# A change to a kernel

A Trainium2 kernel in raw Bass. Each change is traced through the code before it is run; then its result is given, and at the end why.

## The inputs

From the reference program:

~~~python
D_MODEL = 1024
BATCH = 1
SEQ = 512
DEPTH = 2
N_MEM = 256
D_FF = 2816
EPS = 1e-6
ROPE_THETA = 10000.0
GLA_HEADS = 4
GLA_DK = 64
GLA_DV = 128
GLA_RANK = 16
GLA_TAU = 16.0
GLA_CHUNK = 64
GLA_WIDTH = GLA_HEADS * GLA_DV
S5_GROUP = 16
S5_WIDTH = D_MODEL - GLA_WIDTH
S5_GROUPS = S5_WIDTH // S5_GROUP
S5_STATE = 64
S5_DT_MIN = 0.001
S5_DT_MAX = 0.1
ATT_HEADS = 8
ATT_KV_HEADS = 2
ATT_HEAD_DIM = D_MODEL // ATT_HEADS
IDX_HEADS = 8
IDX_DIM = 64
TOPK_MAX = 256
Q_BLOCK = 128
XA_HEADS = 4
XA_HEAD_DIM = D_MODEL // XA_HEADS
N_EVEN = (DEPTH + 1) // 2
N_ODD = DEPTH // 2
EV_SIZES = (GLA_HEADS * GLA_DK, GLA_HEADS * GLA_DK, GLA_WIDTH, GLA_WIDTH, GLA_RANK, S5_WIDTH)
OD_SIZES = (ATT_HEADS * ATT_HEAD_DIM, ATT_KV_HEADS * ATT_HEAD_DIM, ATT_KV_HEADS * ATT_HEAD_DIM,
            IDX_HEADS * IDX_DIM, IDX_DIM, IDX_HEADS)
EV_IN = sum(EV_SIZES)
OD_IN = sum(OD_SIZES)
kernel_name = "hybrid_gla_s5_dsa_macaron_memxattn"
~~~

The reference program's inputs, by name, type and shape:

~~~text
x: float32 [1, 512, 1024]
mem: float32 [1, 256, 1024]
positions: int32 [1, 512]
ffn1_norm: float32 [2, 1024]
ffn1_w_gate: float32 [2, 1024, 2816]
ffn1_w_up: float32 [2, 1024, 2816]
ffn1_w_down: float32 [2, 2816, 1024]
mix_norm: float32 [2, 1024]
ev_w_in: float32 [1, 1024, 2064]
ev_w_out: float32 [1, 1024, 1024]
gla_w_alpha: float32 [1, 16, 256]
gla_b_alpha: float32 [1, 256]
gla_norm: float32 [1, 128]
s5_lambda_re: float32 [1, 32, 64]
s5_lambda_im: float32 [1, 32, 64]
s5_log_dt: float32 [1, 32]
s5_B_re: float32 [1, 32, 64, 16]
s5_B_im: float32 [1, 32, 64, 16]
s5_C_re: float32 [1, 32, 16, 64]
s5_C_im: float32 [1, 32, 16, 64]
s5_D: float32 [1, 32, 16]
s5_w_glu: float32 [1, 512, 512]
s5_b_glu: float32 [1, 512]
od_w_in: float32 [1, 1024, 2120]
od_w_out: float32 [1, 1024, 1024]
xa_norm: float32 [2, 1024]
mem_norm: float32 [1024]
xa_wq: float32 [2, 1024, 1024]
xa_wk: float32 [2, 1024, 1024]
xa_wv: float32 [2, 1024, 1024]
xa_wo: float32 [2, 1024, 1024]
ffn2_norm: float32 [2, 1024]
ffn2_w_gate: float32 [2, 1024, 2816]
ffn2_w_up: float32 [2, 1024, 2816]
ffn2_w_down: float32 [2, 2816, 1024]
final_norm: float32 [1024]
~~~

## The kernel

This version passes the check below. Parts that the changes do not touch are left out, as marked.

~~~python
from contextlib import ExitStack
import numpy as np
import concourse.bass as bass
from concourse import mybir
F32 = mybir.dt.float32
F32R = mybir.dt.float32r
I32 = mybir.dt.int32
ALU = mybir.AluOpType
ACT = mybir.ActivationFunctionType
AX = mybir.AxisListType
P = 128
T = 512
D = 1024
KC = D // P
MEM = 256
FF = 2816
FC = FF // P
# ... lines 18 to 42 left out
FFN_AT = [0, 125, 191, 315]
# ... lines 44 to 83 left out
def kv_free(l, t):
    if l and t == 0:
        return ("idx_acc", len(LOGITS))
    if l:
        return ("kv_out", 12 + t if t < 8 else 20 + (t - 8) // 2) if t < 8 or t % 2 == 0 else None
    return ("kv_out", t - 1) if 2 <= t < 8 else KV_FREE_0.get(t)
TAP_BANKS = [1, 0, 1]
WARM = 11
# ... lines 92 to 100 stand in the diff
SECOND_BANK = 1
HALF_T = T // 2
XQ_BASE, OD_BASE = [13, 36], 21
PAIRS = FFN_AT + XQ_AT + [EV_AT, OD_AT]
_SPLITS = [("n0", 8), ("h0", FC), ("n1", 8), ("y", 4), ("glu", 4), ("gla", 4), ("n2", 8), ("xa0", 8),
           ("n3", 8), ("h1", FC), ("n4", 8), ("h2", FC), ("n5", 8), ("att", 8), ("n6", 8), ("xa1", 8),
# ... lines 107 to 113 left out
LOGITS = [(qb, hd + e) for qb, hd in ((3, 0), (2, 0), (3, 2), (2, 2), (3, 4), (2, 4), (3, 6), (2, 6),
                                      (1, 0), (1, 2), (1, 4), (1, 6)) for e in range(2)]
LOGIT_TILES = range(3, 9)
# ... lines 117 to 156 left out
A_GAINED = 14 * T
# ... lines 158 to 161 left out
SEVEN_HELD = {"S1": 4, "S2": 6, "S4": 0, "S3": 2}
def seven_of(f, p):
    return SEVEN_BEFORE[f] + p - SEVEN[f]
def seven_at(f):
    return sorted(SEVEN).index(f)
def is_seven(b):
    return any(FFN_AT[f] + 2 * at <= b < FFN_AT[f] + 2 * FC for f, at in SEVEN.items())
def sevens_before(b):
    return sum(is_seven(x) for x in range(b))
def build_trunk(nc, xT, memT, pos, vecs, w_alpha, s5b, s5bt, s5c, blocks, mats, mask, rows, stream, out):
    with ExitStack() as ctx:
# ... lines 173 to 175 left out
        def S(name):
            if name not in sems:
                sems[name] = ctx.enter_context(nc.semaphore(name))
            return sems[name]
        ps = ctx.enter_context(nc.psum_tensor("ps", [P, 8, T], F32))
# ... lines 181 to 196 left out
        ones = sb("ones", [P, P])
# ... lines 198 to 237 left out
        def gain(n, k):
            return vec[:, V_GAIN + 8 * n + k:V_GAIN + 8 * n + k + 1]
# ... lines 240 to 252 left out
        def gate_up(p):
            g, u = (ps[:, BANKS[2 * (p % 2) + e], :] for e in range(2))
            return g[:, 0:HALF_T], g[:, HALF_T:T], u[:, 0:HALF_T], u[:, HALF_T:T]
        def kept(p, name):
            return {"c1": sq[:, p % 2, 0:HALF_T], "c5": sq[:, 0, HALF_T:T], "c2": sq[:, 1, HALF_T:T]}[name]
        second = ps[:, SECOND_BANK, 0:HALF_T]
        gained = ar[:, A_GAINED:A_GAINED + KC * T].rearrange("p (k t) -> p k t", k=KC)
        def quarter_of(i, j):
            return gained[:, 4 * (j - 1):4 * j, (i - 1) * HALF_T:i * HALF_T]
        token_sum = ps[:, 6:8, :].rearrange("p b (e t) -> p (b e) t", e=2)
        def held(f, name, part):
            at = SEVEN_HELD[name]
            return X[1 - NORM_TO[FFN_NORM[f]]][:, at:at + 2, part, :].rearrange("p a (e t) -> p a e t", e=2)
        def held_chunk(f, name, part, k):
            e = k % 2
            return X[1 - NORM_TO[FFN_NORM[f]]][:, SEVEN_HELD[name] + k // 2, part, e * HALF_T:(e + 1) * HALF_T]
        block = ctx.enter_context(nc.Block())
        @block.sync
        def _(sp):
# ... lines 272 to 295 left out
            def plain(first, end):
                n = (end - first) // 2
                with sp.Fori(0, n) as i:
                    for e in range(2):
                        for half in range(2):
                            reload(i * 2 + (first + e), (first + e) % 2, half)
                for b in range(first + 2 * n, end):
                    for half in range(2):
                        reload(b, b % 2, half)
            def seven(f, p):
                g, u, n = FFN_AT[f] + 2 * p, FFN_AT[f] + 2 * p + 1, 3 * (seven_of(f, p) - 1)
                again = p > SEVEN[f]
                sp.wait_ge(S("half_split"), g - 1)
                if again:
                    sp.wait_ge(S("w_sum"), n + 1)
                load(g, g % 2, 0)
                sp.wait_ge(S("half_split"), u - 1)
                load(u, u % 2, 0)
                if again:
                    sp.wait_ge(split_ready, g - 1)
                    sp.wait_ge(S("w_sum"), n + 2)
                else:
                    sp.wait_ge(split_ready, u - 1)
                load(u, u % 2, 1)
                sp.wait_ge(split_ready, u - 1 if again else g - 1)
                if again:
                    sp.wait_ge(S("w_sum"), n + 3)
                load(g, g % 2, 1)
            first = 2
            for f in sorted(SEVEN):
                plain(first, FFN_AT[f] + 2 * SEVEN[f])
                for p in range(SEVEN[f], FC + 1):
                    seven(f, p)
                first = FFN_AT[f] + 2 * FC + 2
            plain(first, N_BLOCKS)
# ... lines 331 to 334 left out
        def _(pool):
            def split(b, half):
# ... lines 337 to 343 left out
                if b in HIGH_ON_ACT:
                    pool.wait_ge(S("act_high"), 2 * HIGH_ON_ACT.index(b) + half + 1)
# ... lines 346 to 385 left out
            def seven_product(f, p):
                pool.wait_ge(S("silu"), FC * f + p + 1)
# ... lines 388 to 390 left out
            while b < N_BLOCKS:
                if is_seven(b):
                    f = max(g for g in SEVEN if FFN_AT[g] < b)
                    for p in range(SEVEN[f], FC):
                        if p - 2 >= SEVEN[f]:
# ... lines 396 to 408 left out
        def _(pe):
# ... lines 410 to 417 left out
            def mean_square(n):
                pe.wait_ge(*((S("ones_set"), 1) if n == 0 else (S("std_ready"), n)))
                def turn_over(count):
                    for _ in range(count):
                        pe.matmul(ps[:, 2, 0:P], ones[:], ones[:], start=True, stop=True)
                if n == 0:
                    pe.wait_ge(S("sq_added"), 8)
                    pe.matmul(ps[:, SSQ_BANK, :], ones[:], tg[:, 0, :], start=True, stop=True
                              ).then_inc(S("ssq_done"), 1)
                    return
                if n == 8:
# ... lines 429 to 431 left out
                    for tt in range(4):
                        pe.matmul(ps[:, MEAN_BANK + tt, 0:1], sq[:, 0, tt * P:(tt + 1) * P], ones[:, 0:1],
                                  start=True, stop=False)
                    turn_over(2)
                    for tt in range(4):
                        pe.wait_ge(S("sq_added"), 8 * n + 7 + tt // 2)
                        m = pe.matmul(ps[:, MEAN_BANK + tt, 0:1], tg[:, 0, tt * P:(tt + 1) * P], ones[:, 0:1],
# ... lines 439 to 466 left out
            def project(n, at, nt, x, free_sem, free_base, per, waits0, waits1, between=None, beside=None):
# ... lines 468 to 470 left out
                    pe.wait_ge(s, v)
                for k in range(KC):
                    if k == KC // 2 and n:
                        pe.wait_ge(split_ready, at + 2)
                    if n == 0 and k == 0:
# ... lines 476 to 482 stand in the diff
                                          start=(s == 0), stop=False)
                        pe.wait_ge(S("x_lo"), 1)
                        for t in range(2):
                            pe.matmul(ps[:, BANKS[t], :], W[:, t, 0, 0:P], X[x][:, 0, 1, :], start=False, stop=False)
                        continue
# ... lines 488 to 508 left out
                full, first = (nt - 4) // 4, 1
                if per == 2 and nt < 8:
                    for t in range(4, nt):
                        tile(at + t, ((at + t) % 2, BANKS[t % 4]), x, (free_sem, free_base + 1))
                    return
                if between is not None:
                    for t in range(4, 8):
                        free = [(S("gate_ready"), free_base + 1), (S("up_ready"), free_base + 1),
                                (free_sem, free_base + 2), (free_sem, free_base + 2)][t - 4]
# ... lines 518 to 524 stand in the diff
                            tile(i * 4 + (at + t), ((at + t) % 2, BANKS[t]), x, (free_sem, need))
                for t in range(4 + 4 * full, nt):
                    tile(at + t, ((at + t) % 2, BANKS[t % 4]), x, (free_sem, free_base + t - 3))
            def ffn(f):
                n, at = FFN_NORM[f], FFN_AT[f]
                x, xo = NORM_TO[n], 1 - NORM_TO[n]
                w0 = [(S("h_ready"), 8 * (n - 1) + (3 if f == 2 else 6))] if n else []
                w1 = [(S("h_ready"), 8 * n)] if n else []
                project(n, at, 2 * SEVEN.get(f, FC), x, S("hid_done"), FC * f, 2, w0, w1,
                        (lambda: memory_norm(f // 2)) if f % 2 == 0 else None)
                if f in SEVEN:
                    for p in range(SEVEN[f], FC):
                        seven(f, p)
                dn = at + 2 * FC
                order = DOWN_FIRST_SEVEN if f in SEVEN else DOWN_FIRST
                def down_k(slot, d4, b, nn, start, stop):
                    at = order.index(nn) if start else nn
# ... lines 542 to 545 left out
                def down(b, slot, d4, lo, first):
                    pe.wait_ge(S("half_split"), b + 1)
                    pe.wait_ge(S("x_lo"), lo)
                    for i, nn in enumerate(order if first else range(8)):
# ... lines 550 to 552 left out
                        if first and nn == 0:
                            pe.wait_ge(S("std_ready"), n + 1)
                        if first and nn == 1 and f not in SEVEN:
                            pe.wait_ge(S("hid_done"), FC * (f + 1))
                        if first and nn == 1 and f in SEVEN:
                            pe.wait_ge(S("gate_ready"), FC * (f + 1) - 1)
                        if first and nn == 7 and f in SEVEN:
                            pe.wait_ge(S("gate_ready"), FC * (f + 1))
                        m = down_k(slot, d4, b, nn, first, False)
# ... lines 562 to 565 left out
                with pe.Fori(1, 5) as i:
# ... lines 567 to 580 left out
            def seven(f, p):
                x, at = NORM_TO[FFN_NORM[f]], FFN_AT[f] + 2 * p
                q, n = seven_of(f, p), 4 * seven_at(f)
                c11, c21, c12, _ = gate_up(p)
                first = p == SEVEN[f]
                def tokens(i, j):
                    t = slice((i - 1) * HALF_T, i * HALF_T)
# ... lines 588 to 603 left out
                if first:
                    pe.wait_ge(S("s_lo"), n + 1)
                product(c12, "T1", summed("S1"), start=True).then_inc(S("m_done"), 1)
                pe.wait_ge(S("u_lo"), 3 * q + 2)
                pe.wait_ge(S("m_kept"), 3 * q + 1)
                if first:
                    pe.wait_ge(S("s_lo"), n + 2)
                product(c21, "T2", summed("S2")).then_inc(S("m_done"), 1)
                pe.wait_ge(split_ready, at + 1)
                pe.wait_ge(S("m_kept"), 3 * q + 2)
                if first:
                    pe.wait_ge(S("s_lo"), n + 3)
                product(c12, "B22", summed("S4"), stop=True).then_inc(S("half_done"), 1)
                pe.wait_ge(S("half_split"), at + 2)
                pe.wait_ge(S("m_kept"), 3 * q + 3)
                if first:
                    pe.wait_ge(S("s_lo"), n + 4)
                product(c21, "T3", summed("S3")).then_inc(S("block_done"), 1)
                pe.wait_ge(split_ready, at + 2)
                if not first:
# ... lines 624 to 652 left out
            def memory_norm(l):
                pe.wait_ge(S("msq_added"), 8 * l + 8)
                pe.matmul(ps[:, 1, 0:MEM], ones[:], std[:, MEM:T], start=True, stop=True).then_inc(S("mssq_done"), 1)
# ... lines 656 to 719 left out
            def gla():
# ... lines 721 to 766 left out
                def mean(hd):
# ... lines 768 to 772 left out
                    pe.matmul(ps[:, hd % 2, :], ones[:], sq[:, hd % 2, :], start=True, stop=True
# ... lines 774 to 903 left out
            def logit_pair(j):
                qb, first = LOGITS[2 * j]
                nk = (qb + 1) * P
                pe.wait_ge(S("rope_done"), first // 2 + 2)
                if j >= 1:
                    pe.wait_ge(S("idx_acc"), 2 * j)
                for e in range(2):
                    r = slice(64 * e, 64 * e + 64)
                    pe.matmul(ps[:, e, 0:nk], Pt[10 + first // 2][r, qb * P:(qb + 1) * P],
                              Pt[14][r, 0:nk], start=True, stop=True).then_inc(S("logit_mm"), 1)
            def odd_inputs():
                od_values()
                for u in range(OD_TILES):
                    def beside(k):
                        if u in LOGIT_TILES and k in LOGIT_CHUNKS:
                            logit_pair(2 * (u - LOGIT_TILES[0]) + LOGIT_CHUNKS.index(k))
# ... lines 920 to 925 left out
                    elif u == 1:
                        free = (S("std_ready"), 6)
                    elif u < 6:
# ... lines 929 to 933 left out
            def attention(fill):
                def scores(i):
                    g, qb = UNITS[i]
                    nk = (qb + 1) * P
                    pe.wait_ge(S("rope_done"), OD_ORDER.index(8 + g) + 1)
# ... lines 939 to 1083 left out
                pe.wait_ge(S("proj_out"), 13)
                gla_alpha()
                values(EV_V_AT, 0, T, EV_V_BANKS)
                values(EV_V_AT, 1, T, EV_V_BANKS, lambda: s5_outputs(3))
                for q in range(2, 4):
                    values(EV_V_AT, q, T, EV_V_BANKS)
# ... lines 1090 to 1096 stand in the diff
            even_inputs()
            gla()
            out_proj(0, OUT_CHUNKS, [X_LO_GLU + k + 1 for k in range(4)] + [X_LO_GLA + k + 1 for k in range(4)],
                     [(S("gla_o"), 2)], beside=lambda t: kv_tile(0, 11 + t) if t < 5 else None)
            cross(0, 2, [(S("h_ready"), 14)], [(S("h_ready"), 16)])
            out_proj(1, [(0, k) for k in range(KC)], [X_LO_XA[0] + max(k + 1, 4) for k in range(8)], [])
# ... lines 1103 to 1119 left out
        def _(act):
            step = [0]
            def chain(ins, wait=True):
                step[0] += 1
                ins.then_inc(S("act_step"), 1)
                if wait:
# ... lines 1126 to 1131 stand in the diff
                    act.wait_ge(S("ones_set"), 1)
                    act.activation(col[:, 0:1], ones[:, 0:1], ACT.Square)
                    act.wait_ge(S("vec_in"), 16)
                    for k in range(KC):
                        if k in X_PIECES:
                            act.wait_ge(S(f"x_in{k}"), 16)
                        hi(X[to][:, k, 0, :], h[:, k, :], 0, scale=gain(0, k))
                        if k < 4:
                            half, q = k // 2, k % 2
                            c = quarter(half, q)
                            act.wait_ge(S(f"{'raw' if q else 'piece'}1{'ab'[half]}"), 16)
                            act.activation(W[:, 1, 0, c], raw[:, 1, c], ACT.Copy).then_inc(S("piece_high"), 1)
# ... lines 1144 to 1149 stand in the diff
                    if between is not None:
                        between(k)
                    act.wait_ge(S("h_ready"), 8 * (n - 1) + k + 1)
                    if to is not None:
                        if n in (1, 4, 5) and k >= 4:
                            f = {1: 0, 4: 1, 5: 2}[n]
# ... lines 1156 to 1158 left out
                        hi(X[to][:, k, 0, :], h[:, k, :], 0, scale=gain(n, k))
                    act.wait_ge(S("sq_added"), 8 * n + k - 1)
                    if n == 8 and k == KC - 1:
                        for e in range(2):
                            act.wait_ge(S("h_ready"), 8 * (n - 1) + k + 1 + e)
                            c = slice(e * T // 2, (e + 1) * T // 2)
                            act.activation(sq[:, k % 2, c], h[:, k, c], ACT.Square).then_inc(S("sq_ready"), 1)
# ... lines 1166 to 1185 stand in the diff
                act.wait_ge(S("ssq_done"), n + 1)
                if n >= 1:
                    act.wait_ge(S("rstd_ready"), n)
                if n == 8:
                    act.activation(std[:, 0:4], ps[:, MEAN_BANK:MEAN_BANK + 4, 0], ACT.Sqrt, bias=epsc[:, 0:1]
                                   ).then_inc(S("std_ready"), 1)
                    act.activation(h[:, Y_POOL[1], :], h[:, Y_POOL[1], :], ACT.Copy, scale=gain(8, Y_POOL[1]))
                    act.wait_ge(S("rstd_rows"), 2)
                    act.activation(tu[:, 0, :], ps[:, Y_BANKS[1], :], ACT.Copy).then_inc(S("y_rows"), 1)
# ... lines 1195 to 1203 left out
            def ffn(f, beside=None, behind=None):
                at, xo = FFN_AT[f], 1 - NORM_TO[FFN_NORM[f]]
                def silu(i, s):
                    act.wait_ge(S("gate_ready"), i * 2 + (FC * f + s + 1))
                    act.activation(sg[:, s, :], tg[:, s, :], ACT.Silu).then_inc(S("silu"), 1)
                def table(q):
                    sl = q % 2
                    m, c, sn = kv[:, 4 * sl * T:(4 * sl + 1) * T], kv[:, (4 * sl + 2) * T:(4 * sl + 3) * T], \
                        kv[:, (4 * sl + 3) * T:(4 * sl + 4) * T]
                    act.wait_ge(S("s5_turn"), q + 1)
                    if q >= 2:
                        act.wait_ge(S(f"tab_out{sl}"), 16)
                    chain(act.activation(sn, m, ACT.Sin, scale=TWO_PI_BELOW))
                    chain(act.activation(m, m, ACT.Abs))
# ... lines 1218 to 1253 stand in the diff
                        act.wait_ge(S("block_done"), used)
                    ch = [6, 7, 4, 5][d4]
                    act.activation(X[xo][:, ch:ch + 1, 0, :], hid[:, d, :], ACT.Copy).then_inc(S("x_hi"), 1)
                if f in SEVEN:
                    act.wait_ge(S("m_done"), 3 * SEVEN_BEFORE[f + 1])
# ... lines 1259 to 1261 left out
                for s in range(1 if f in SEVEN else 0, 2):
                    silu(last, s)
# ... lines 1264 to 1266 left out
                if f == 1:
                    for d in range(4, 20):
                        part(slice(d, d + 1), d % 4, dn + d - 3)
                        if d in TABLES_BEHIND:
                            tables(TABLES_BEHIND.index(d))
                else:
                    with act.Fori(1, 5) as i:
# ... lines 1274 to 1279 left out
            def sums_high(f, names):
                for name in names:
                    i = 4 * seven_at(f) + ["S1", "S2", "S4", "S3"].index(name)
                    act.wait_ge(S("s_sum"), i + 1)
                    if name in ("S4", "S3"):
# ... lines 1285 to 1292 stand in the diff
                        act.wait_ge(*raw_sem(f, p, name))
                        src = raw_of(f, name)
                    else:
                        if name == "T3":
                            act.wait_ge(S("w_sum3"), q + 1)
                        else:
                            act.wait_ge(S("w_sum"), 3 * q + ("T1", "T2", "T4").index(name) + 1)
                        src = weight_sum(name)
                    if name in ("B11", "T1", "T2"):
                        if p > at:
                            act.wait_ge(S("m_done"), 3 * (q - 1) + ("B11", "T1", "T2").index(name) + 1)
# ... lines 1304 to 1306 left out
                    act.activation(unit(f, name, 0), src, ACT.Copy).then_inc(S("u_hi"), 1)
                def keep(p, name):
                    q, i = seven_of(f, p), ("c1", "c5", "c2").index(name)
                    c11, c21, c12, c22 = gate_up(p)
                    act.wait_ge(S("m_done"), 3 * q + i + 1)
                    before = 3 * (q - 1) + {"c2": 1, "c5": 2, "c1": 0}[name]
# ... lines 1313 to 1325 stand in the diff
                for name in ("T3", "B21"):
                    high(at, name)
                for p in range(at, FC):
                    high(p, "T4")
                    if p > at:
                        silu((p - 1) // 2, (p - 1) % 2)
# ... lines 1332 to 1340 left out
            def memory_squares(l):
                m = area(A_MEM, 4 * T).rearrange("p (k m) -> p k m", m=MEM)
                act.wait_ge(S(f"mem_in{l}"), 16)
                for k in range(KC):
                    if k >= 2:
                        act.wait_ge(S("msq_added"), 8 * l + k - 1)
                    act.activation(sq[:, k % 2, 0:MEM], m[:, k, :], ACT.Square).then_inc(S("msq_ready"), 1)
            def memory(l):
                act.wait_ge(S("mssq_done"), l + 1)
                act.wait_ge(S("rstd_ready"), [1, 5][l])
                act.activation(std[:, 0:MEM], ps[:, 1, 0:MEM], ACT.Sqrt, bias=epsc[:, 0:1]
                               ).then_inc(S("mstd"), 1)
            def memory_split(l):
# ... lines 1354 to 1356 left out
                for k in range(KC):
                    act.activation(memX[:, k, 0, :], m[:, k, :], ACT.Copy).then_inc(S("mem_hi"), 1)
            def kv_out(l, t):
                act.wait_ge(S("block_done"), kv_block(l, t) + 1)
                if t < 8:
                    act.activation(KT[:, t, :], ps[:, kv_bank(l, t), 0:MEM], ACT.Copy
                                   ).then_inc(S("kv_out"), 1)
                elif t % 2 == 1:
                    quarter = (t - 8) // 2
                    act.activation(VM[:, :, quarter * MEM:(quarter + 1) * MEM],
                                   ps[:, kv_bank(l, t), :].rearrange("p (m d) -> p m d", m=2), ACT.Copy
                                   ).then_inc(S("kv_out"), 1)
            def gla_log():
# ... lines 1370 to 1378 left out
                chain(act.activation(g, g, ACT.Exp, scale=-1.0))
                act.activation(g, g, ACT.Ln, bias=1.0).then_inc(S("g_ln"), 1)
            def gla_decay():
                for p in range(2):
# ... lines 1383 to 1386 left out
                    act.activation(tg[:, p, :], bc, ACT.Exp, scale=1.0 / GLA_TAU).then_inc(S("g_eb"), 1)
                    act.activation(area(A_KINV + p * T), bc, ACT.Exp, scale=-1.0 / GLA_TAU).then_inc(S("g_einv"), 1)
                    act.activation(col[:, p * 8:p * 8 + 8], bc.rearrange("p (c i) -> p c i", i=64)[:, :, 63],
                                   ACT.Exp, scale=1.0 / GLA_TAU).then_inc(S("g_decay"), 1)
                for p in range(2):
                    act.wait_ge(S("g_rel"), p + 1)
                    act.activation(tu[:, p, :], tu[:, p, :], ACT.Exp, scale=-1.0 / GLA_TAU).then_inc(S("g_eend"), 1)
            def gla():
# ... lines 1395 to 1401 left out
                def root(hd):
# ... lines 1403 to 1405 left out
                    act.activation(std[:], ps[:, hd % 2, :], ACT.Sqrt, bias=epsc[:, 0:1], scale=float(KC)
# ... lines 1407 to 1409 left out
                for p in range(2):
                    act.activation(kend_t[:, :, p, :], ps[:, 6 + p, :].rearrange("p (t f) -> p t f", t=4), ACT.Copy
# ... lines 1412 to 1436 left out
            def weights_high(b):
                s = b % 2
                for half in range(2):
# ... lines 1440 to 1442 left out
                    act.activation(W[:, s, 0, c], raw[:, s, c], ACT.Copy).then_inc(S("act_high"), 1)
# ... lines 1444 to 1446 left out
            def s5_constants():
                act.wait_ge(S("th_ready"), 1)
                act.activation(tiny[:, 6, :], tiny[:, 5, :], ACT.Abs).then_inc(S("th_abs"), 1)
                act.activation(tiny[:, 8, :], tiny[:, 5, :], ACT.Sin).then_inc(S("th_trig"), 1)
                act.wait_ge(S("th_abs"), 1)
                act.activation(tiny[:, 7, :], tiny[:, 6, :], ACT.Sin, scale=-1.0, bias=epsc[:, 1:2]
                               ).then_inc(S("th_trig"), 1)
# ... lines 1454 to 1467 left out
            def s5_weights():
                for i in range(3):
                    act.wait_ge(S("s5_tr"), i + 1)
                    for c in range(2):
                        act.activation(b_in(i, c), ps[:, 6 + c, :], ACT.Copy).then_inc(S("s5_w"), 1)
# ... lines 1473 to 1476 left out
            def s5():
# ... lines 1478 to 1492 left out
                for tt in range(4):
                    act.activation(val[:, tt, :], ps[:, EV_V_BANKS[tt], :], ACT.Copy,
                                   scale=col[:, 16 + tt:17 + tt]).then_inc(S("gla_v"), 1)
# ... lines 1496 to 1506 left out
            def tables(i):
# ... lines 1508 to 1511 left out
                act.activation(c, c, ACT.Sin, scale=-1.0, bias=epsc[:, 1:2]).then_inc(S("tab"), 1)
            def swap(u):
# ... lines 1514 to 1520 left out
                for at in range(0, P, 2 * n):
                    for lo, up in ((at, at + n), (at + n, at)):
                        m = act.activation(ps[lo:lo + n, 6 + i % 2, :], ps[up:up + n, b, :], ACT.Copy)
                m.then_inc(S("rope_s"), 1)
            def odd_inputs():
# ... lines 1526 to 1530 left out
                for u in range(OD_TILES):
# ... lines 1532 to 1537 left out
                    if u == 0:
                        act.wait_ge(S("rcol_ready"), 2)
                        for tt in range(4):
                            act.wait_ge(S("wi_ready"), tt + 1)
                            act.activation(od_val[:, tt, :], ps[:, BANKS[tt], 0:2 * P],
                                           ACT.Copy, scale=col[:, 16 + tt:17 + tt]).then_inc(S("od_v"), 1)
            def attention(fill):
# ... lines 1545 to 1554 left out
                def normalise(i):
# ... lines 1556 to 1558 left out
                    for j in range(4):
                        m = act.activation(pr[j], pr[j], ACT.Copy, scale=col[:, c + 12 + j:c + 13 + j])
                    m.then_inc(S("att_p"), 1)
                def copy(i, kc):
# ... lines 1563 to 1566 left out
                    act.activation(area(A_PT + kc * T), ps[:, 6 + nt % 2, :], ACT.Copy).then_inc(S("att_t"), 1)
# ... lines 1568 to 1592 left out
            def cross(l):
                def exps(hd):
                    pb, c = A_XP + (hd % 2) * 2 * T, 16 * (hd % 2)
                    act.wait_ge(S("xa_nm"), 4 * l + hd + 1)
                    for qb in range(QB):
                        e = act.activation(area(pb + qb * MEM, MEM),
                                           ps[:, XS_BANKS[hd % 2] + qb // 2, (qb % 2) * MEM:(qb % 2 + 1) * MEM],
                                           ACT.Exp, scale=XA_DIM ** -0.5, bias=col[:, c + 4 + qb:c + 5 + qb],
                                           accum_out=col[:, c + 8 + qb:c + 9 + qb])
                    e.then_inc(S("xa_p"), 1)
                def copies(hd):
                    for mc in range(2):
                        act.wait_ge(S("xa_tr"), 8 * l + 2 * hd + mc + 1)
                        act.activation(split_p(hd, mc, 0), ps[:, BANKS[2 + mc], :], ACT.Copy).then_inc(S("xa_t"), 1)
                def value(hd):
                    if hd == 2:
                        act.wait_ge(S("block_done"), XQ_AT[l] + 8)
                    act.activation(split_v(hd, 0), value_of(hd), ACT.Copy).then_inc(S("xv_hi"), 1)
# ... lines 1611 to 1672 left out
        def _(dve):
# ... lines 1674 to 1681 left out
            def norm(n, factor, mm_sem, mm_base, banks):
                to = NORM_TO[n] if n < 8 else None
                def lower(k):
# ... lines 1685 to 1687 left out
                    dve.scalar_tensor_tensor(X[to][:, k, 1, :], h[:, k, :], gain(n, k),
# ... lines 1689 to 1707 left out
                else:
                    for k in range(KC):
                        if mm_sem is not None and k < 7:
                            dve.wait_ge(mm_sem, mm_base[0] + k + 1)
                        elif mm_sem is not None:
# ... lines 1713 to 1731 left out
                            add_square(k - 1)
                    if n < 8:
                        lower(KC - 1)
                        add_square(KC - 1)
                if 0 < n < 8:
# ... lines 1737 to 1749 stand in the diff
                    return
                dve.reciprocal(rstd[:], std[:]).then_inc(S("rstd_ready"), 1)
                dve.wait_ge(S("rstd_ready"), n + 1)
            def token_add(f, name):
                n = seven_at(f)
                i = ["S1", "S2", "S4", "S3"].index(name)
                dve.wait_ge(S("gained"), 13 * n + (13 if name == "S3" else 12))
                if name in ("S2", "S4"):
                    dve.wait_ge(S("s_lo"), 4 * n + i)
                left, right = {"S1": (token_sum, quarter_of(2, 1)), "S2": (token_sum, quarter_of(1, 1)),
# ... lines 1760 to 1765 stand in the diff
                                  held(f, name, 0).bitcast(F32), ALU.subtract).then_inc(S("s_lo"), 1)
            def norm_after_ffn(n, f):
                norm(n, 0.5, S("down_out"), (7 * f, FFN_AT[f] + FFN_BLOCKS), DOWN_BANKS)
            def norm_after_out(n, o):
                norm(n, 1.0, None, (None, o), [BANKS[t % 4] for t in range(8)])
            def ffn(f, beside=None, behind=None):
                at, xo = FFN_AT[f], 1 - NORM_TO[FFN_NORM[f]]
                def gate(i, s):
                    dve.wait_ge(S("block_done"), i * 4 + (at + 2 * s + 1))
                    dve.tensor_tensor(tg[:, s, :], ps[:, BANKS[2 * s], :], rstd[:], ALU.mult
                                      ).then_inc(S("gate_ready"), 1)
                    dve.wait_ge(S("block_done"), i * 4 + (at + 2 * s + 2))
                    dve.tensor_tensor(tu[:, s, :], ps[:, BANKS[2 * s + 1], :], rstd[:], ALU.mult
                                      ).then_inc(S("up_ready"), 1)
                    dve.wait_ge(S("up_ready"), i * 2 + (FC * f + s + 1))
                    dve.wait_ge(S("silu"), i * 2 + (FC * f + s + 1))
                    j = i * 2 + s
                    dst = hid[:, j:j + 1, :] if isinstance(i, int) else hid[:, bass.ds(j, 1), :]
                    dve.tensor_tensor(dst, sg[:, s:s + 1, :], tu[:, s:s + 1, :], ALU.mult
                                      ).then_inc(S("hid_done"), 1)
                def part(d, d4, count):
                    ch = [6, 7, 4, 5][d4]
                    dve.wait_ge(S("x_hi"), count)
                    dve.tensor_tensor(X[xo][:, ch:ch + 1, 1, :], hid[:, d, :],
                                      X[xo][:, ch:ch + 1, 0, :].bitcast(F32), ALU.subtract
                                      ).then_inc(S("x_lo"), 1)
# ... lines 1792 to 1826 stand in the diff
                    for d in range(4):
                        low_part(d)
                    for s in range(2):
                        gate(last, s)
                dve.wait_ge(S("hid_done"), FC * (f + 1))
                if beside is not None:
                    beside()
                if f == 0:
                    steps = s5_all_weights()
                    for d in range(4, 20):
                        part(slice(d, d + 1), d % 4, base + d + 1)
                        if 5 <= d < 19:
                            next(steps)
                elif f == 1:
                    for d in range(4, 20):
                        low_part(d)
                        if d in TABLES_BEHIND:
                            tables(TABLES_BEHIND.index(d))
                else:
                    with dve.Fori(1, 5) as i:
# ... lines 1847 to 1852 left out
            def seven(f, gate, low_part):
                at = SEVEN[f]
                def add(p, name):
# ... lines 1856 to 1865 left out
                    elif name == "T2":
# ... lines 1867 to 1880 left out
                def join(p, name):
# ... lines 1882 to 1887 left out
                    elif name == "C22":
# ... lines 1889 to 1897 left out
                    dve.wait_ge(S("hid_done"), FC * f + p - 1)
                    dve.tensor_tensor(tu[:, s, :], ps[:, BANKS[2 * s + 1], :], rstd[:], ALU.mult
                                      ).then_inc(S("up_ready"), 1)
                def gate_out(p):
                    s = p % 2
# ... lines 1903 to 1914 stand in the diff
                add(at, "T4")
                low(at, "T2")
                gate((at - 1) // 2, (at - 1) % 2)
                for p in range(at, FC):
                    more = p + 1 < FC
# ... lines 1920 to 1935 left out
                    if not more:
                        dve.wait_ge(S("hid_done"), FC * f + 4)
                        low_part(0)
                        low_part(1)
                join(FC - 1, "C11")
                last, s = FC - 1, (FC - 1) % 2
                gate_out(last)
                dve.wait_ge(S("up_ready"), FC * (f + 1))
                dve.wait_ge(S("silu"), FC * (f + 1))
                dve.tensor_tensor(hid[:, last, :], sg[:, s, :], tu[:, s, :], ALU.mult).then_inc(S("hid_done"), 1)
                low_part(2)
                low_part(3)
# ... lines 1948 to 1965 left out
            def memory_sum(l):
                so_far = ps[:, 1, MEM:T]
                for k in range(KC):
                    dve.wait_ge(S("msq_ready"), 8 * l + k + 1)
                    if k == 0:
                        ins = dve.tensor_copy(so_far, sq[:, 0, 0:MEM])
                    else:
                        dve.wait_ge(S("msq_added"), 8 * l + k)
                        ins = dve.tensor_tensor(std[:, MEM:T] if k == KC - 1 else so_far, so_far,
                                                sq[:, k % 2, 0:MEM], ALU.add)
                    ins.then_inc(S("msq_added"), 1)
            def memory(l):
                m = area(A_MEM, 4 * T).rearrange("p (k m) -> p k m", m=MEM)
                dve.wait_ge(S("mstd"), l + 1)
                chain(dve.reciprocal(std[:, MEM:T], std[:, 0:MEM]))
                for k in range(KC):
                    g = vec[:, V_MEMG + k:V_MEMG + k + 1]
                    dve.scalar_tensor_tensor(m[:, k, :], m[:, k, :], g, std[:, MEM:T], ALU.mult, ALU.mult
                                             ).then_inc(S("mem_n"), 1)
                dve.wait_ge(S("mem_n"), 8 * l + 8)
# ... lines 1986 to 2008 left out
            def s5_constants():
# ... lines 2010 to 2067 left out
            def turns(q):
                if q == 0:
                    dve.wait_ge(S("time_in"), 16)
                time = area(A_TIME).rearrange("p (j k) -> p j k", j=4)
                ph = sc5[:, C_PH + 4 * q:C_PH + 4 * q + 4].unsqueeze(2).to_broadcast([P, 4, NK])
                pl = sc5[:, C_PL + 4 * q:C_PL + 4 * q + 4].unsqueeze(2).to_broadcast([P, 4, NK])
                a, b = (kv[:, (4 * (q % 2) + i) * T:(4 * (q % 2) + i + 1) * T].rearrange("p (j k) -> p j k", j=4)
                        for i in range(2))
                chain(dve.tensor_tensor(a, time, ph, ALU.mult))
                chain(dve.tensor_scalar(b, a, MAGIC, MAGIC, ALU.add, ALU.subtract))
                chain(dve.tensor_tensor(a, a, b, ALU.subtract))
                chain(dve.tensor_tensor(b, time, pl, ALU.mult))
                chain(dve.tensor_tensor(a, a, b, ALU.add))
                chain(dve.tensor_scalar(b, a, MAGIC, MAGIC, ALU.add, ALU.subtract))
                dve.tensor_tensor(a, a, b, ALU.subtract).then_inc(S("s5_turn"), 1)
# ... lines 2083 to 2340 left out
            def odd_inputs():
# ... lines 2342 to 2344 left out
                for u in range(OD_TILES):
                    first = 4 * (u + 1 - LOGIT_TILES[0])
                    if u + 1 in LOGIT_TILES:
                        add_logit(first)
                        add_logit(first + 1)
                    def later_pair():
                        add_logit(first + 2)
                        add_logit(first + 3)
# ... lines 2353 to 2359 left out
                    elif 8 <= u < 14:
# ... lines 2361 to 2460 left out
            dve.memset(ones[:], 1.0 / D).then_inc(S("ones_set"), 1)
            dve.wait_ge(S("ones_set"), 1)
            dve.tensor_copy(ones_r[:], ones[:]).then_inc(S("ones_set"), 1)
# ... lines 2464 to 2498 left out
            for k in range(KC - len(Y_POOL)):
                dve.scalar_tensor_tensor(h[:, k, :], h[:, k, :], gain(8, k), ps[:, Y_BANKS[0], :], ALU.mult, ALU.mult
# ... lines 2501 to 2507 left out
def lay_out(inp):
# ... lines 2509 to 2519 left out
    def ffn(name, l):
        gate, up = wide(a[f"{name}_w_gate"][l]), wide(a[f"{name}_w_up"][l])
        add(np.stack([gate, up], axis=1).reshape(2 * FC, P, KC, P))
        down = rows_of(a[f"{name}_w_down"][l], 1).reshape(FC, P, 8, P)
        down[0] = down[0][:, DOWN_FIRST_SEVEN if 2 * l + (name == "ffn2") in SEVEN else DOWN_FIRST]
        add(down)
    def memory(l):
        wv = a["xa_wv"][l]
        return list(wide(a["xa_wk"][l])) + [
            b for quarter in range(4) for b in rows_of(wv[:, quarter * MEM:(quarter + 1) * MEM], 4)]
# ... lines 2530 to 2536 left out
    region = {f"{kind}{t}": b for kind, each in (("k", memory(0)), ("g", glu), ("o", outs)) for t, b in enumerate(each)}
# ... lines 2538 to 2551 left out
    for b in memory(1):
# ... lines 2553 to 2604 left out
~~~

## The check

Each version is built for the chip and then run in the instruction-level simulator with its race detector on. The run must end, and the outputs must be finite and agree with the reference within bounds. A version can fail by a data race, a semaphore race, a deadlock, NaN or inf, wrong values, a read of memory that it has not written, or a refusal by the build. The simulator fills memory that was never written with NaN and refuses most reads of bytes that still belong to an earlier tile.

## Change 1, to the kernel above

~~~diff
--- before.py
+++ after.py
@@ -92,9 +92,9 @@
 X_PIECES = [0, 1, 2, 3, 4, 6]
 NORM_TO = [0, 1, 1, 1, 0, 1, 1, 1]
 FFN_NORM = [0, 3, 4, 7]
-CONSTANTS_AT, TABLES_AT = [0, 2, 3, 4, 5], 6
+CONSTANTS_AT, TABLES_AT = [1, 2, 3, 5, 6], 7
 OUT_NORM = [2, 3, 6, 7]
-SEVEN = {1: 3, 3: 3}
+SEVEN = {0: 12, 1: 3, 2: 6, 3: 3}
 TABLES_BEHIND = (10, 16)
 SEVEN_BEFORE = {f: sum(FC - at for g, at in SEVEN.items() if g < f) for f in range(5)}
 SUM_BANKS = {"T1": 6, "T2": 7, "T4": 0}
@@ -476,7 +476,7 @@
                         pe.wait_ge(S("x_hi"), 1)
                         for t in range(2):
                             for _ in range(3 * t):
-                                pe.matmul(ps[:, 7, 0:P], ones[:], ones[:], start=True, stop=True)
+                                pe.matmul(ps[:, 1, 0:P], ones[:], ones[:], start=True, stop=True)
                             pe.wait_ge(S("quarter"), t + 1)
                             for s in range(2):
                                 pe.matmul(ps[:, BANKS[t], :], W[:, t, s, 0:P], X[x][:, 0, 0, :],
@@ -518,7 +518,7 @@
                         tile(at + t, ((at + t) % 2, BANKS[t % 4]), x, free)
                     between()
                     first = 2
-                if full >= 1:
+                if full >= first:
                     with pe.Fori(first, 1 + full) as i:
                         for t in range(4):
                             need = (i * 2 + (t // 2 - 1) if per == 2 else i * 4 + (t - 3)) + free_base
@@ -1090,7 +1090,7 @@
             kv_at = [0]
             pe.wait_ge(S("ones_set"), 1)
             for _ in range(WARM):
-                pe.matmul(ps[:, 7, 0:P], ones[:], ones[:], start=True, stop=True)
+                pe.matmul(ps[:, 1, 0:P], ones[:], ones[:], start=True, stop=True)
             ffn(0)
             project(1, EV_AT, 4, 1, S("proj_out"), 0, 1,
                     [(S("h_ready"), 3)], [(S("h_ready"), 8)], beside=s5_beside)
@@ -1126,6 +1126,15 @@
                     act.wait_ge(S("act_step"), step[0])
             def hi(dst, src, count, **kw):
                 act.activation(dst, src, ACT.Copy, **kw).then_inc(S("x_hi"), 1)
+            def token_operands(n, k):
+                if k < 4:
+                    act.activation(gained[:, k, :], h[:, k, :], ACT.Copy, scale=gain(n, k)).then_inc(S("gained"), 1)
+                else:
+                    act.activation(gained[:, k, 0:HALF_T], h[:, k, 0:HALF_T], ACT.Copy, scale=gain(n, k)
+                                   ).then_inc(S("gained"), 1)
+                for c in {4: [] if n == 4 else [4], 5: [4, 5] if n == 4 else [5]}.get(k, [k] if k > 5 else []):
+                    act.activation(token_sum[:, c - 4, :], h[:, c, HALF_T:T], ACT.Copy, scale=gain(n, c)
+                                   ).then_inc(S("gained"), 1)
             def norm(n, between=None):
                 to = NORM_TO[n] if n < 8 else None
                 if n == 0:
@@ -1144,6 +1153,8 @@
                     for k in range(KC):
                         act.activation(area(k * T) if k else ps[:, SSQ_BANK, :], h[:, k, :], ACT.Square
                                        ).then_inc(S("sq_ready"), 1)
+                    for k in range(KC):
+                        token_operands(0, k)
                 if n == 8:
                     act.activation(tiny[:, 0, 0:1], epsc[:, 0:1], ACT.Sqrt)
                 for k in range(KC if n else 0):
@@ -1166,20 +1177,13 @@
                         continue
                     act.activation(sq[:, k % 2, :], h[:, k, :], ACT.Square).then_inc(S("sq_ready"), 1)
                     if n in FFN_NORM and FFN_NORM.index(n) in SEVEN:
-                        if k < 4:
-                            act.activation(gained[:, k, :], h[:, k, :], ACT.Copy, scale=gain(n, k)
-                                           ).then_inc(S("gained"), 1)
-                        else:
-                            act.activation(token_sum[:, k - 4, :], h[:, k, HALF_T:T], ACT.Copy, scale=gain(n, k)
-                                           ).then_inc(S("gained"), 1)
-                            act.activation(gained[:, k, 0:HALF_T], h[:, k, 0:HALF_T], ACT.Copy, scale=gain(n, k)
-                                           ).then_inc(S("gained"), 1)
+                        token_operands(n, k)
                 if n == 0:
                     act.wait_ge(S("eps_set"), 2)
                 if 0 < n < 8:
                     act.wait_ge(S("sq_added"), 8 * n + 8)
                     act.activation(X[1 - to][:, 0, 0, :], ps[:, SSQ_BANK, :], ACT.Copy).then_inc(S("ssq_hi"), 1)
-                if n in FFN_NORM and FFN_NORM.index(n) in SEVEN:
+                if n and n in FFN_NORM and FFN_NORM.index(n) in SEVEN:
                     sums_high(FFN_NORM.index(n), ("S1", "S2"))
                 if n == 8:
                     act.activation(h[:, Y_POOL[0], :], h[:, Y_POOL[0], :], ACT.Copy, scale=gain(8, Y_POOL[0]))
@@ -1218,36 +1222,10 @@
                     chain(act.activation(c, m, ACT.Sin, scale=-TWO_PI_BELOW, bias=epsc[:, 1:2]))
                     act.dma_start(s5_tables[q], kv[:, (4 * sl + 2) * T:(4 * sl + 4) * T]).then_inc(S(f"tab_out{sl}"), 16)
                 last = FC // 2 - 1
-                if f in SEVEN:
-                    seven(f, silu)
-                elif f == 0:
+                if f == 0:
                     act.dma_start(area(A_CRAW, 2 * T), s5c.rearrange("p c j o -> p (c j o)")).then_inc(S("s5c_in"), 16)
                     act.dma_start(area(A_BRAW, 2 * T), s5bt.rearrange("p c j o -> p (c j o)")).then_inc(S("b_raw"), 16)
-                    for i in range(last):
-                        for s in range(2):
-                            silu(i, s)
-                        if i == 0:
-                            memory_squares(0)
-                        if i == 1:
-                            memory(0)
-                        if i == CONSTANTS_AT[2]:
-                            s5_constants()
-                        if i >= TABLES_AT:
-                            table(i - TABLES_AT)
-                elif f == 2:
-                    for i in range(2):
-                        for s in range(2):
-                            silu(i, s)
-                        if i == 0:
-                            memory_squares(1)
-                    memory(1)
-                    with act.Fori(2, last) as i:
-                        for s in range(2):
-                            silu(i, s)
-                else:
-                    with act.Fori(0, last) as i:
-                        for s in range(2):
-                            silu(i, s)
+                seven(f, silu, table)
                 dn = at + 2 * FC
                 def part(d, d4, used):
                     if used is not None:
@@ -1285,8 +1263,17 @@
                         act.wait_ge(S("ssq_done"), FFN_NORM[f] + 1)
                     act.activation(held(f, name, 0), token_sum.rearrange("p (a e) t -> p a e t", e=2), ACT.Copy
                                    ).then_inc(S("s_hi"), 1)
-            def seven(f, silu):
+            def seven(f, silu, table):
                 at = SEVEN[f]
+                def aside(p):
+                    if f in (0, 2) and p == 1:
+                        memory_squares(f // 2)
+                    if f in (0, 2) and p == 3:
+                        memory(f // 2)
+                    if f == 0 and p == CONSTANTS_AT[2] + 1:
+                        s5_constants()
+                    if f == 0 and TABLES_AT <= p < TABLES_AT + 4:
+                        table(p - TABLES_AT)
                 def high(p, name):
                     q, b = seven_of(f, p), FFN_AT[f] + 2 * p
                     if name in ("B11", "B22", "B21"):
@@ -1313,13 +1300,18 @@
                     if before > 0:
                         act.wait_ge(S("m_joined"), before)
                     act.activation(kept(p, name), c12 if name == "c5" else c21, ACT.Copy).then_inc(S("m_kept"), 1)
-                sums_high(f, ("S4",))
-                silu(0, 0)
+                if f == 0:
+                    silu(0, 0)
+                    sums_high(f, ("S1", "S2", "S4"))
+                else:
+                    sums_high(f, ("S4",))
+                    silu(0, 0)
                 act.wait_ge(S("s_lo"), 4 * seven_at(f) + 3)
                 act.activation(token_sum, quarter_of(1, 1), ACT.Copy).then_inc(S("gained"), 1)
                 sums_high(f, ("S3",))
                 for p in range(1, at - 1):
                     silu(p // 2, p % 2)
+                    aside(p)
                 for name in ("B11", "T1", "T2", "B22"):
                     high(at, name)
                 silu((at - 1) // 2, (at - 1) % 2)
@@ -1737,13 +1729,8 @@
                     dve.wait_ge(S("ssq_hi"), n)
                     dve.tensor_tensor(X[1 - to][:, 0, 1, :], ps[:, SSQ_BANK, :], X[1 - to][:, 0, 0, :].bitcast(F32),
                                       ALU.subtract).then_inc(S("ssq_lo"), 1)
-                if n in FFN_NORM and FFN_NORM.index(n) in SEVEN:
-                    f = FFN_NORM.index(n)
-                    token_add(f, "S1")
-                    token_low(f, "S1")
-                    token_add(f, "S2")
-                    token_low(f, "S2")
-                    token_add(f, "S4")
+                if n and n in FFN_NORM and FFN_NORM.index(n) in SEVEN:
+                    first_sums(FFN_NORM.index(n))
                 dve.wait_ge(S("std_ready"), n + 1)
                 if n == 8:
                     dve.reciprocal(col[:, 0:4], std[:, 0:4]).then_inc(S("rstd_ready"), 1)
@@ -1760,6 +1747,12 @@
                                "S4": (quarter_of(1, 2), token_sum), "S3": (token_sum, quarter_of(2, 1))}[name]
                 dve.tensor_tensor(token_sum, left, right, ALU.add if name == "S1" else ALU.subtract
                                   ).then_inc(S("s_sum"), 1)
+            def first_sums(f):
+                token_add(f, "S1")
+                token_low(f, "S1")
+                token_add(f, "S2")
+                token_low(f, "S2")
+                token_add(f, "S4")
             def token_low(f, name):
                 dve.wait_ge(S("s_hi"), 4 * seven_at(f) + ["S1", "S2", "S4", "S3"].index(name) + 1)
                 dve.tensor_tensor(held(f, name, 1), token_sum.rearrange("p (a e) t -> p a e t", e=2),
@@ -1792,35 +1785,7 @@
                 def low_part(d):
                     part(slice(d, d + 1), d % 4, X_LO_HID[f] + d + 1)
                 last = FC // 2 - 1
-                if f in SEVEN:
-                    seven(f, gate, low_part)
-                elif f == 0:
-                    parts = s5_constants()
-                    for i in range(last):
-                        for s in range(2):
-                            gate(i, s)
-                        if i == 0:
-                            memory_sum(0)
-                        if i == 1:
-                            memory(0)
-                        if i in CONSTANTS_AT:
-                            next(parts)
-                        if i >= TABLES_AT:
-                            turns(i - TABLES_AT)
-                elif f == 2:
-                    for i in range(2):
-                        for s in range(2):
-                            gate(i, s)
-                        if i == 0:
-                            memory_sum(1)
-                    memory(1)
-                    with dve.Fori(2, last) as i:
-                        for s in range(2):
-                            gate(i, s)
-                else:
-                    with dve.Fori(0, last) as i:
-                        for s in range(2):
-                            gate(i, s)
+                seven(f, gate, low_part)
                 base = X_LO_HID[f]
                 if f not in SEVEN:
                     dve.wait_ge(S("hid_done"), FC * f + 4)
@@ -1903,12 +1868,26 @@
                     dve.wait_ge(S("m_joined"), 3 * seven_of(f, p) + 3)
                     dve.tensor_tensor(tg[:, s, :], ps[:, BANKS[2 * s], :], rstd[:], ALU.mult
                                       ).then_inc(S("gate_ready"), 1)
+                parts = s5_constants()
+                def aside(p):
+                    if f in (0, 2) and p == 1:
+                        memory_sum(f // 2)
+                    if f == 0 and p in CONSTANTS_AT:
+                        next(parts)
+                    if f in (0, 2) and p == (3 if f else 4):
+                        memory(f // 2)
+                    if f == 0 and TABLES_AT <= p < TABLES_AT + 4:
+                        turns(p - TABLES_AT)
                 gate(0, 0)
+                if f == 0:
+                    first_sums(f)
                 token_low(f, "S4")
                 token_add(f, "S3")
                 for p in range(1, at - 1):
                     gate(p // 2, p % 2)
-                token_low(f, "S3")
+                    if p == 1:
+                        token_low(f, "S3")
+                    aside(p)
                 add(at, "T1")
                 add(at, "T2")
                 low(at, "T1")
~~~

### Trace

1. Hunks in order.
- Constants: `CONSTANTS_AT` becomes [1,2,3,5,6], `TABLES_AT` becomes 7, and `SEVEN` gains 0:12 and 2:6.
- PE: the warm-up matmuls in `project` (n = 0) and the `WARM` loop write bank 1 instead of 7. The `Fori` guard becomes `full >= first`.
- ACT: `token_operands` is new (`gained`, banks 6 and 7, semaphore `gained`). `norm(0)` calls it for 8 chunks. `sums_high` S1 and S2 move into `seven` for f = 0. The old loops go, and `aside` takes over the memory, S5 and table work.
- DVE: `first_sums` is factored out and placed after `gate(0, 0)` for f = 0. The old loops go. `aside` is new, and `token_low(f, "S3")` moves to p == 1.

2. Block arithmetic. FC = 22. `SEVEN_BEFORE` becomes [0, 10, 29, 45, 64]. `seven_at` gives 0, 1, 2, 3, and the `s_lo`, `s_sum`, `s_hi` and `gained` bases derive from it. On sync, f = 0 runs `plain(2, 24)`, then `seven` for p = 12..22 over blocks 24 to 45. `first` is then 46. f = 1 runs plain 46..130, f = 2 runs 171..202, and f = 3 runs 237..320. No block is skipped or doubled. The first trip, p = 12, has `again` false, so its negative n is unused. The last, p = 22, has n = 27 and waits for `w_sum` 30, which is 10 pairs times three.

3. PE tiles. For f = 0, nt = 24 and full = 5. Tiles 4..7 go through `between`, `Fori(2, 6)` covers 8..23, and the tail `range(24, 24)` is empty. For f = 2, nt = 12 and full = 2. `Fori(2, 3)` makes one trip over 8..11, with an empty tail. For f = 1 and 3, nt = 6 returns early through `per == 2 and nt < 8`. The new guard holds in each case that reaches it.

4. `gained` counts. For n = 0, k = 0..3 give 4, and the first halves of k = 4..7 give 4. The `token_sum` copies are [4], [5], [6], [7], 4 more. That makes 12, and the copy before S3 makes 13. For n = 4, k = 4 gives [] and k = 5 gives [4, 5], again 12. `token_add` waits for 13n + 12 and 13n + 13, with n = 0 and 2. The counts match.

5. Can the f = 0 handshake lock?
- DVE runs `gate(0,0)`, which needs silu 1, and ACT does that silu first. DVE then adds S1 (`s_sum` 1), ACT copies it (`s_hi` 1), and DVE forms the low part (`s_lo` 1).
- S2 follows with 2, 2, 2. S4 follows with `s_sum` 3, `s_hi` 3, `s_lo` 3.
- ACT waits for `s_lo` 3, overwrites `token_sum` and raises `gained` to 13. DVE adds S3 (`s_sum` 4), and ACT copies it (`s_hi` 4), then does silu 1.
- DVE runs gate 1, needing silu 2, and then `token_low` S3. Every wait has an earlier producer.
For f = 1 and 3, `range(1, 2)` holds only p = 1, so the S3 move changes nothing.

6. Does a removed loop take a producer with it? `memory_squares` and `memory_sum` sit at p = 1 on ACT and DVE. PE's `memory_norm` comes after tile 7, which needs `hid_done` 2 (for f = 0), and that is already produced by gates 0 and 1. ACT's `memory` is at p = 3 after silu 3, whose tiles 6 and 7 precede `between`. DVE's is at p = 4 for f = 0. Tiles 8 and 9 follow `memory_norm`, so gate 4 can finish. For f = 2 it is p = 3, and ACT has already supplied silu 3 and then `mstd`. Both positions lie in `range(1, 11)` and `range(1, 5)`.

7. S5 work. DVE runs the generator at p = 1, 2, 3, 5 and 6, five `next` calls as before. ACT runs `s5_constants` at p = 4. It formerly came after the third DVE piece and before the fourth, and that order holds: third at p = 3, ACT at p = 4, fourth at p = 5. Tables run at p = 7..10, four on each side, inside `range(1, 11)`. For f other than 0 the generator object is created but never advanced.

8. Banks 6 and 7 in norm 0. The old warm-up wrote bank 7 on PE. With ACT now filling `token_sum`, those matmuls would have collided, and bank 1 avoids that. Is bank 1 free? `memory_sum` writes it only after `gate(0, 1)`, whose `block_done` waits follow the warm-up in PE order. The Trainium skill says matmuls complete in program order, so this closes. The remaining question is `SSQ_BANK`, which ACT writes in norm 0. Its value is left out, so equality with 1 cannot be excluded.

9. Banks 6 and 7 in norm 4. This norm follows a down projection, and DVE drains `DOWN_BANKS` chunk by chunk. ACT's writes into bank 6 are held back to k = 5, after `h_ready` for chunk 5. Chunks 6 and 7 go to bank 7 after `h_ready` for chunk 6. This is safe if banks 6 and 7 belong to chunks no later than 5 and 6. `down` makes chunk 7 wait for the last `gate_ready` when f is in `SEVEN`. The list itself is left out. A missing guard would be a bank collision, but the delayed copy fits such a map.

10. `held` memory. For f = 0 and 2 the sums occupy X[1]. The next norm and the hidden parts also write X[1]. ACT's `act.wait_ge(S("m_done"), 3 * SEVEN_BEFORE[f + 1])` precedes later parts, and `h_ready` of the next norm depends on the down matmuls, which follow every product on PE. In norm 4, ACT's `ssq_hi` uses X[1] chunk 0, while S4 goes there only after `ssq_done` 5. X[1] in norm 0 has no shown user.

11. `gained` occupies ar from 14T to 22T. Norm 0's squares use `area(k * T)`, up to 8T, so they are disjoint. `A_MEM`, `A_CRAW`, `A_BRAW` and `A_TIME` are left out. An overlap would race a DMA with the sums, and nothing printed shows one. The operations themselves are legal: ACT writes fp32 to PSUM, and each DVE add takes one PSUM operand and one SBUF quarter.

12. Parity. `at` = 12 and 6 are even where 3 was odd, and block 24 is even where 131 was odd. `load(g, g % 2, …)`, `BANKS[2 * (p % 2) + e]`, `kept` with p % 2, and the `f` arguments to `raw_of` and `unit` are general. FC − 1 is odd in every case. `lay_out` picks `DOWN_FIRST_SEVEN` by membership, matching PE's `order`.

13. Weighing. The counters, block ranges and handshakes close for all four FFNs. The riskiest new access is ACT's copy of chunks into banks 6 and 7, closed by the move of the warm-up matmuls to bank 1 and by the delayed [4, 5] at n = 4. The left-out bank and area constants keep a data race as the main alternative. The forecast is a pass.

Verdict before the run: it passes the check (chance of passing: 66 in 100).

### Result

The version passed the check.

## Why change 1 passed

A near version failed with a data race:

~~~text
PsumBankConflict: PSUM bank conflict (core 0): Activation WRITE(ps) and the earlier PE WRITE(ps) both use PSUM bank 7, partitions 0-31, and nothing orders them: the earlier instruction is PE instruction #16 and engine Activation is only synchronized with PE instructions through #0.
Prior Instruction I-4449 :  PE Matmult out=[dt.float32@ps_set+3584:[[4096, 128], [1, 128]]] in=[dt.float32@ones_set:[[128, 128], [1, 128]], dt.float32@ones_set:[[128, 128], [1, 128]]] start_tensor_calc=True stop_tensor_calc=True tile_size=(128, 128) tile_position=(0, 0) 
[cut]
~~~

From that version to this one:

~~~diff
--- before.py
+++ after.py
@@ -477,5 +477,5 @@
                         for t in range(2):
                             for _ in range(3 * t):
-                                pe.matmul(ps[:, 7, 0:P], ones[:], ones[:], start=True, stop=True)
+                                pe.matmul(ps[:, 1, 0:P], ones[:], ones[:], start=True, stop=True)
                             pe.wait_ge(S("quarter"), t + 1)
                             for s in range(2):
@@ -1091,5 +1091,5 @@
             pe.wait_ge(S("ones_set"), 1)
             for _ in range(WARM):
-                pe.matmul(ps[:, 7, 0:P], ones[:], ones[:], start=True, stop=True)
+                pe.matmul(ps[:, 1, 0:P], ones[:], ones[:], start=True, stop=True)
             ffn(0)
             project(1, EV_AT, 4, 1, S("proj_out"), 0, 1,
~~~

The easiest place to break was the new traffic on banks 6 and 7 during `norm(0)`. `token_operands(0, k)` makes the Activation engine copy chunks 6 and 7 into `token_sum[:, 2:4]`, which is bank 7. PE issues `ones` matmuls too, both in the `WARM` loop and in `for _ in range(3 * t)`, and no printed wait in `norm(0)` before those copies orders them after these matmuls; the `ssq_done` wait comes only later.

The near version kept `ps[:, 7, 0:P]` in both places. Its message names a PE write and an Activation write on bank 7, with Activation synchronized with PE only through #0. The matmul's two operands are `ones_set`, so it is a `ones` matmul. The Activation instruction is cut from the message, but the kernel before the change passed with these matmuls in bank 7, and the printed Activation writes to bank 7 that the change adds beside them are those copies.

Writing `ps[:, 1, 0:P]` removes the shared bank. The first printed use of bank 1 by another engine is ordered: `memory_sum` follows `gate(0, 1)`, whose `block_done` waits come after the `ones` matmuls on PE, and the Trainium skill's TensorE page has matmuls complete in program order.

The deciding rule comes from the message and from the skill's PSUM page: two engines must not access one bank and quadrant with nothing that orders them, even at disjoint columns. In the kernel before the change no printed line wrote `token_sum` in norm 0: the loop that holds those copies is `range(KC if n else 0)`, and 0 was not in `SEVEN`. So these copies did not meet the matmuls in bank 7.

On a chip. No chip run of this version is shown, and a pass in the simulator leaves that open.

The trace in hindsight. The forecast was right. Step 8 decided it: the `ones` matmuls would meet the Activation copies in bank 7, and bank 1 avoids that. Recounted: `SEVEN_BEFORE` [0, 10, 29, 45, 64], 12 then 13 for `gained`, `w_sum` 30, and `Fori(2, 6)` over tiles 8 to 23 all hold. Step 8 left `SSQ_BANK` open, step 9 guessed the `DOWN_BANKS` map, and step 11 left the area constants open; all rest on left-out lines. The clean simulator run settles those doubts for the checker, though it does not print the constants.

To carry over. When a change makes another engine write a PSUM bank earlier in the program, list every dummy or warm-up matmul that uses that bank, and look for a wait that orders them; a result nobody reads still occupies its bank.
